# A change to a kernel

A Trainium2 kernel in raw Bass. Each change is traced through the code before it is run; then its result is given, and at the end why.

## The inputs

From the reference program:

~~~python
D_MODEL = 1024
BATCH = 1
SEQ = 512
DEPTH = 2
DEC_BATCH = 8
DEC_SEQ = 1
PAST_LEN = 2048
PAGE_SIZE = 128
N_MIXERS = 2
N_GMLP = (DEPTH + 1) // 2
N_ATT = DEPTH // 2
CHUNK = 128
GMLP_WIDTH = 2 * D_MODEL
GMLP_GROUPS = 8
GMLP_GROUP_DIM = GMLP_WIDTH // GMLP_GROUPS
N_HEADS = 16
HEAD_DIM = D_MODEL // N_HEADS
N_KV_HEADS = 4
GROUP = N_HEADS // N_KV_HEADS
IDX_HEADS = 8
IDX_DIM = 64
TOPK_MAX = 256
Q_BLOCK = 128
ROPE_THETA = 10000.0
IDX_SCALE = (IDX_DIM ** -0.5) * (IDX_HEADS ** -0.5)
ATT_SIZES = (N_HEADS * HEAD_DIM, N_KV_HEADS * HEAD_DIM, N_KV_HEADS * HEAD_DIM,
             IDX_HEADS * IDX_DIM, IDX_DIM, IDX_HEADS)
ATT_PROJ = sum(ATT_SIZES)
PEER_HEADS = 8
N_KEYS = 128
N_EXPERTS = N_KEYS * N_KEYS
PEER_TOPK = 16
PEER_KEY_DIM = 256
PEER_HALF = PEER_KEY_DIM // 2
PEER_BLOCK = 128
EPS = 1e-6
kernel_name = "gmlp_dsa_peer_hybrid_step"
~~~

The reference program's inputs, by name, type and shape:

~~~text
x_prompt: float32 [1, 512, 1024]
x_sample: float32 [8, 1, 1024]
cache_k: float32 [1, 160, 128, 4, 64]
cache_v: float32 [1, 160, 128, 4, 64]
cache_idx_k: float32 [1, 160, 128, 64]
page_table: int32 [8, 16]
norm_mix_g: float32 [2, 1024]
norm_ffn_g: float32 [2, 1024]
gmlp_w_in: float32 [1, 1024, 4096]
gmlp_v_g: float32 [1, 2048]
gmlp_w_s: float32 [1, 8, 128, 128]
gmlp_b_s: float32 [1, 8, 128]
gmlp_w_out: float32 [1, 2048, 1024]
att_w_in: float32 [1, 1024, 2120]
att_q_norm_g: float32 [1, 64]
att_k_norm_g: float32 [1, 64]
att_idx_k_norm_g: float32 [1, 64]
att_w_out: float32 [1, 1024, 1024]
peer_w_q: float32 [2, 1024, 2048]
peer_sub_k1: float32 [2, 128, 128]
peer_sub_k2: float32 [2, 128, 128]
peer_u: float32 [2, 16384, 1024]
peer_v: float32 [2, 16384, 1024]
~~~

## The kernel

This version passes the check below. Parts that the changes do not touch are left out, as marked.

~~~python
import math
from contextlib import ExitStack
import numpy as np
import concourse.bass as bass
from concourse import mybir
F32 = mybir.dt.float32
F32R = mybir.dt.float32r
BF16 = mybir.dt.bfloat16
U32 = mybir.dt.uint32
I32 = mybir.dt.int32
ALU = mybir.AluOpType
ACT = mybir.ActivationFunctionType
AX = mybir.AxisListType.X
P = 128
D = 1024
KC = D // P
TP, TS = 512, 8
T = TP + TS
HT = T // 2
NB = 5
BLOCK = [(b * P, P) for b in range(4)] + [(TP, TS)]
# ... lines 22 to 25 left out
NHEAD, NKV, HD, IH = 16, 4, 64, 8
PH, NK, TOPK = 8, 128, 16
# ... lines 28 to 36 stand in the diff
          ("att", 20), ("ao", 8), ("q1", HTN), ("s1", NK), ("y1", NK)]
BASE = {}
N_SLABS = 0
for _name, _n in PHASES:
    BASE[_name] = N_SLABS
    N_SLABS += _n
LEN = dict(PHASES)
DVE_TILES = {}
_t = 0
for _name, _n in PHASES:
    DVE_TILES[_name] = _t
# ... lines 48 to 52 left out
        self.at = 0
    def up(self, by=1):
        self.at = self.at + by
        return by
# ... lines 57 to 73 left out
def build(nc, a, outs, layers=2):
    LAST_L = layers - 1
    stop_slab = N_SLABS if layers == 2 else BASE["att"]
    es = ExitStack()
    with es:
        def sem(name):
            return es.enter_context(nc.semaphore(name))
        START = 16512
        def at(name, shape, dt, offset):
            assert offset + int(np.prod(shape[1:])) * mybir.dt.size(dt) <= 212800, (name, offset)
            return nc.alloc_sbuf_tensor_at(name, shape, dt, offset=START + offset)
        place = [0]
        def sb(name, shape, dt=F32):
            t = at(name, shape, dt, place[0])
            place[0] += (int(np.prod(shape[1:])) * mybir.dt.size(dt) + 31) // 32 * 32
            return t
        x = sb("x", [P, KC, T])
        h_at = place[0]
        h_hi = sb("h_hi", [P, KC, T], F32R)
        h_lo = sb("h_lo", [P, KC, T], F32R)
# ... lines 94 to 97 left out
        ident = sb("ident", [P, P])
        ones = sb("ones", [P, P])
        gains = sb("gains", [P, 4, KC])
# ... lines 101 to 106 stand in the diff
        rms = sb("rms", [P, T])
        rstd = sb("rstd", [P, T])
        top = place[0]
        def region(start=None):
            p = [top if start is None else start]
            def take(name, shape, dt=F32):
                t = at(name, shape, dt, p[0])
                p[0] += (int(np.prod(shape[1:])) * mybir.dt.size(dt) + 31) // 32 * 32
                take.end = p[0]
                return t
            take.end = p[0]
            return take
        take = region()
# ... lines 120 to 138 left out
        take = region()
# ... lines 140 to 151 left out
        topd = take("topd", [P, PH, TOPK])
        topp = take("topp", [P, PH, TOPK], U32)
        row = take("row", [P, 2, PH, TOPK], U32)
# ... lines 155 to 162 stand in the diff
        topvS = take("topvS", [P, 1, TOPK])
        topdS = take("topdS", [P, 1, TOPK])
        toppS = take("toppS", [P, 1, TOPK], U32)
# ... lines 166 to 169 left out
        expert = take("expert", [P, TOPK], U32)
# ... lines 171 to 186 stand in the diff
        workS = at("workS", [P, 2, P], F32, rms_at + 1024)
        cworkS = at("cworkS", [P, 1, TOPK * TOPK], F32, rms_at + 1024)
# ... lines 189 to 201 stand in the diff
        qi_at = take.end
# ... lines 203 to 234 left out
        take = region(max(after_tiles, again_take.end))
# ... lines 236 to 269 left out
        tied = at("tied", [P, SK], F32, h_at)
# ... lines 271 to 278 stand in the diff
        loaded, x_loaded = sem("loaded"), sem("x_loaded")
# ... lines 280 to 289 left out
        dve_step, act_step = sem("dve_step"), sem("act_step")
        gate_exp_in, gate_exp_done = sem("gate_exp_in"), sem("gate_exp_done")
        route_done, routeT_done = sem("route_done"), sem("routeT_done")
        slotT_done, hot_done, gate_mm = sem("slotT_done"), sem("hot_done"), sem("gate_mm")
        gate_taken = sem("gate_taken")
        gate_stored = [sem(f"gate_stored{r}") for r in range(2)]
        act_stored = [sem(f"act_stored{r}") for r in range(2)]
        group_loaded = [sem(f"group_loaded{r}") for r in range(2)]
        y_mult, y_hi_done, y_lo_done = sem("y_mult"), sem("y_hi_done"), sem("y_lo_done")
        qS_done, s_sc_done, s_sc_taken = sem("qS_done"), sem("s_sc_done"), sem("s_sc_taken")
        h_rows_done, h_rows_taken = sem("h_rows_done"), sem("h_rows_taken")
        s_gate_in, s_gate_done, expert_done = sem("s_gate_in"), sem("s_gate_done"), sem("expert_done")
# ... lines 302 to 307 stand in the diff
        rms_h_done, rope_done = sem("rms_h_done"), sem("rope_done")
# ... lines 309 to 327 left out
                "k": lambda j: kT2[:, j, :], "v": lambda j: vA[:, j, :], "q": lambda j: qA[:, j, :]}
# ... lines 329 to 335 stand in the diff
            def load(n, r):
                sp.dma_start(raw[r][:], a["slabs"][n].rearrange("p (c m) -> p c m", c=KC)).then_inc(
                    raw_loaded[r], 16)
            sp.dma_start(x[:], a["xT"]).then_inc(x_loaded, 16)
            for r in range(4):
                load(r, r)
            def next_load(q, r):
                sp.wait_ge(hi_done, q * 4 + (r - 3))
                sp.wait_ge(lo_done, q * 4 + (r - 3))
# ... lines 345 to 349 left out
            def peer_loads(l, last):
                q0 = BASE[f"s{l}"] // 4
                H0 = l * 2 * NG
                done = [0]
                def step(q, r):
                    next_load(q + (q0 + 1), r)
                    n = q * 4 + r
                    sp.wait_ge(acc_free_act, n + (l * NK + 3))
                    sp.dma_start(act_d[l][n], gelu[:, r % 2, :]).then_inc(act_stored[r % 2], 16)
                def steps(count):
                    with sp.Fori(done[0] // 4, (done[0] + count) // 4, 1) as q:
                        for r in range(4):
                            step(q, r)
                    done[0] += count
                def store_gates(chunk, cpar, taken):
# ... lines 365 to 379 stand in the diff
                return sp.value_load(table[0:1, bass.ds(b * PAGES + u * UNIT + j, 1)], min_val=0, max_val=NPOOL - 1)
            loads(4, BASE["s0"] + 4)
            peer_loads(0, min(stop_slab, BASE["ao"] + 4))
            if layers == 2:
                sp.wait_ge(att_loaded, 16 * N_ATT)
                with sp.Fori(0, NU, 1) as u:
                    for b in range(0, TS, 2):
                        sp.wait_ge(unit_used, u * TS + (b + 1))
                        for j in range(UNIT):
                            sp.dma_start(unit[b % 4][:, j, :], a["ck"][bass.ds(page(b, u, j), 1)].squeeze(0)).then_inc(
# ... lines 390 to 399 left out
        def _(pe):
            def slab(n, r, par, m_hi, m_lo, start=True, stop=True, free=None, made=None):
# ... lines 402 to 414 left out
                last.then_inc(slab_done, 1)
            def dense(n, r, par, m_hi, m_lo, free, made=None):
                pe.wait_ge(hi_done, n + 1)
                pe.wait_ge(lo_done, n + 1)
# ... lines 419 to 425 stand in the diff
            def norm(k):
# ... lines 427 to 491 left out
                def steps(i, made=None):
                    for r in range(4):
                        slab(i + (BASE[phase] + r), r % 2, r % 2, hh, hl,
                             free=(acc_free_dve, i + (DVE_TILES[phase] + r + 1)), made=made if r == 0 else None)
# ... lines 496 to 499 left out
            def peer(l):
                base = BASE[f"s{l}"]
                done = [0]
                def s_slab(i, k):
                    dense(i + (base + k), k % 2, k % 2, hh, hl, free=(acc_free_act, i + (ACT_TILES[f"s{l}"] + k + 1)))
                def s_only(count):
                    with pe.Fori(done[0], done[0] + count, 2) as i:
                        s_slab(i, 0)
                        s_slab(i, 1)
                    done[0] += count
# ... lines 510 to 518 left out
                H0 = l * 2 * NG
                pe.wait_ge(acc_free_dve, DVE_TILES[f"q{l}"] + HTN + 2)
                pe.wait_ge(subk_loaded, 16 * (l + 1))
                pe.wait_ge(qS_done, l + 1)
                for j in range(2):
                    last = pe.matmul(acc[0:SR, 1, 0, j * P:(j + 1) * P], qS[:, j, :], subk[:, 2 * l + j, :],
                                     start=True, stop=True)
                last.then_inc(s_sc_done, 1)
                for c in range(KC):
                    last = pe.transpose(acc[0:SR, c // 4, 1, (c % 4) * P:(c % 4 + 1) * P], hS[:, c, :], ident[:])
                last.then_inc(h_rows_done, 1)
                for b, (t0, w) in enumerate(BLOCK[:NDB]):
                    B = l * NDB + b
                    if b == 3:
                        pe.wait_ge(v_sum_done, l + 1)
                        pe.wait_ge(h_rows_taken, l + 1)
                        for c in range(KC):
                            last = pe.matmul(acc[:, 0, 1, c * TS:(c + 1) * TS], v_sum[0:SR, c * P:(c + 1) * P],
                                             sel_t[:], start=True, stop=True)
                        last.then_inc(s_y_done, 1)
                    if b:
                        pe.wait_ge(gate_taken, 2 * (H0 + b * P // HG) + 2)
                        pe.wait_ge(slotT_done, B)
# ... lines 542 to 548 left out
                        pe.wait_ge(s_sc_taken, l + 1)
# ... lines 550 to 564 stand in the diff
                def y_group(j, par):
                    for c in range(GRP):
                        m_hi = lambda k: y_hi[par][:, k, :]
                        m_lo = lambda k: y_lo[par][:, k, :]
                        if c == 0:
# ... lines 570 to 578 stand in the diff
                n_rot = [0]
                D0 = DVE_TILES["att"]
# ... lines 581 to 757 left out
        def _(act):
# ... lines 759 to 767 left out
            def ahead(q, r, last=False):
                if not last:
                    split(q + 1 if r == 3 else q, (r + 1) % 4)
# ... lines 771 to 782 left out
            act.dma_start(ident[:], a["ident"]).then_inc(loaded, 16)
            act.dma_start(iota[:], a["iota"]).then_inc(loaded, 16)
            act.dma_start(vgain[:], a["vgain"].partition_broadcast(P)).then_inc(loaded, 16)
            act.dma_start(mbias[:].rearrange("p g t -> p (g t)"), a["mbias"].partition_broadcast(P)).then_inc(loaded, 16)
            act.dma_start(wsT[:], a["wsT"]).then_inc(loaded, 16)
            act.dma_start(wdiag[:], a["wdiag"]).then_inc(loaded, 16)
            act.dma_start(subk[:, 0:2, :], a["subk"][:, 0:2, :]).then_inc(subk_loaded, 16)
            act.dma_start(subk[:, 2:4, :], a["subk"][:, 2:4, :]).then_inc(subk_loaded, 16)
# ... lines 791 to 796 stand in the diff
            def v_steps(q, first):
                for r in range(4):
                    ahead(q, r)
# ... lines 800 to 836 left out
            def plain(phase, last=False):
                q0 = BASE[phase] // 4
                with act.Fori(q0, q0 + LEN[phase] // 4, 1) as q:
                    for r in range(4):
                        ahead(q, r)
# ... lines 842 to 844 left out
            def peer(l):
                q0 = BASE[f"s{l}"] // 4
                B0 = BASE[f"s{l}"]
                done = [0]
                H0 = l * 2 * NG
                def s_step(q, r):
                    ahead(q + q0, r)
                    n = q * 4 + r
# ... lines 853 to 859 stand in the diff
                            s_step(q, r)
                    done[0] += count
                def take_gates(half, cpar, hpar, w=HG):
                    for q in range(2):
                        act.wait_ge(gate_mm, half * 2 + q + 1)
                        t0 = hpar * HG + q * 4
                        act.activation(gout[cpar][:, :, t0:t0 + 4].rearrange("p i t -> p t i"),
                                       misc[:, q, :].rearrange("p (t i) -> p t i", t=4),
                                       ACT.Copy).then_inc(gate_taken, 1)
                J = NK // GRP
                W0 = l * NK
                def load_group(j, par):
                    act.dma_start(abuf[par][:], act_d[l][bass.ds(j * GRP, GRP)].rearrange("i p t -> p i t")).then_inc(
                        group_loaded[par], 16)
                    act.dma_start(gbuf[par][:], gate_d[l][:, :, bass.ds(j * GRP, GRP), :].rearrange(
# ... lines 875 to 886 stand in the diff
                for b, (t0, w) in enumerate(BLOCK[:NDB]):
                    B = l * NDB + b
                    for j in range(4):
                        act.wait_ge(score_done, 4 * B + j + 1)
                        act.activation(sc[0:w, 4 * j:4 * j + 4, :].rearrange("p k i -> p (k i)"),
                                       misc[0:w, j, :], ACT.Copy).then_inc(score_taken, 1)
                    if b == 0:
                        act.wait_ge(h_rows_done, l + 1)
                        act.activation(h_rows[0:SR].rearrange("p (k d) -> p k d", k=2), acc[0:SR, :, 1, :],
                                       ACT.Copy).then_inc(h_rows_taken, 1)
                    if b == 2:
                        act.wait_ge(dots_done, l + 1)
                        act.activation(dot_act[0:SR], dot[0:SR], ACT.Gelu_apprx_tanh).then_inc(dot_act_done, 1)
                    s_only(8)
                    if b == 1:
                        act.wait_ge(s_gate_in, l + 1)
                        act.activation(routeS[0:SR, 2], topdS[0:SR], ACT.Exp).then_inc(s_gate_done, 1)
                    act.wait_ge(gate_exp_in, B + 1)
# ... lines 905 to 917 stand in the diff
                            if r % 2 == 0:
# ... lines 919 to 958 stand in the diff
                n_norm = [0]
# ... lines 960 to 1088 left out
        def _(dve):
# ... lines 1090 to 1240 left out
            def sample_dot(l, k):
# ... lines 1242 to 1246 left out
                dve.tensor_tensor_reduce(out=v_sum[0:SR], in0=rows[k % 2][0:SR], in1=h_rows[0:SR], scale=1.0, scalar=0.0,
                                         op0=ALU.mult, op1=ALU.add, accum_out=dot[0:SR, k:k + 1]).then_inc(rows_used, 1)
            def sample_value(l, k):
# ... lines 1250 to 1252 left out
                if k == 0:
                    dve.tensor_scalar(v_sum[0:SR], rows[0][0:SR], weight, None, ALU.mult).then_inc(rows_used, 1)
                else:
# ... lines 1256 to 1261 stand in the diff
                for t in range(HG):
                    dve.tensor_scalar(hot1[par][:, t, :], iota[:], idxT[:, 0, t0 + t:t0 + t + 1], None, ALU.is_equal)
                    last = dve.tensor_scalar(hot_gate[par][:, t, :], iota[:], idxT[:, 1, t0 + t:t0 + t + 1],
                                             gateT[:, t0 + t:t0 + t + 1], ALU.is_equal, ALU.mult)
                last.then_inc(hot_done, 1)
            def peer(l):
# ... lines 1268 to 1272 left out
                H0 = l * 2 * NG
# ... lines 1274 to 1280 left out
                for b, (t0, w) in enumerate(BLOCK[:NDB]):
# ... lines 1282 to 1285 left out
                    if b == 1:
                        dve.wait_ge(s_gate_done, l + 1)
                        shares(SR, 1, routeS, gsumS).then_inc(dve_step, step.up())
                    if b == 2:
                        dve.wait_ge(dot_act_done, l + 1)
                        dve.tensor_tensor(dot_act[0:SR], dot_act[0:SR], routeS[0:SR, 2, 0], ALU.mult).then_inc(
# ... lines 1292 to 1338 stand in the diff
                dve.wait_ge(att_loaded, 16 * N_ATT)
# ... lines 1340 to 1558 left out
        def _(pool):
# ... lines 1560 to 1565 left out
            def ahead(q, r, last=False):
                if not last:
                    split(q + 1 if r == 3 else q, (r + 1) % 4)
            def plain(q0, count):
                with pool.Fori(q0, q0 + count, 1) as q:
                    for r in range(4):
                        ahead(q, r)
# ... lines 1573 to 1584 left out
            def peer(l):
                q0 = BASE[f"s{l}"] // 4
                done = 0
                def fetch(of, l, k, j):
                    if j >= 2:
                        pool.wait_ge(rows_used, j - 1)
                    pool.indirect_dma_start(out=rows[k % 2][0:SR, :], out_offset=None, in_=a[f"{of}{l}"],
                                            in_offset=bass.IndirectOffsetOnAxis(ap=expert[0:SR, k:k + 1], axis=0)).then_inc(
# ... lines 1593 to 1600 stand in the diff
                    plain(q0 + done // 4, 2)
# ... lines 1602 to 1607 left out
                    done += 4
                    for r in range(P // HG):
                        ahead(q0 + (done + r) // 4, r % 4)
# ... lines 1611 to 1640 stand in the diff
                for dst, src in ((cosT, "cos"), (sinT, "sin"), (rot, "rot"), (headones, "headones"), (again, "again"),
# ... lines 1642 to 1648 left out
                def scale(s):
# ... lines 1650 to 1701 left out
def layout(i, layers=2):
# ... lines 1703 to 1718 left out
    arrays = {
# ... lines 1720 to 1729 left out
        "wcaus": (s <= t).astype(f),
# ... lines 1731 to 1736 stand in the diff
        arrays[f"v{l}"] = np.asarray(i["peer_v"])[l]
# ... lines 1738 to 1782 left out
~~~

## The check

Each version is built for the chip and then run in the instruction-level simulator with its race detector on. The run must end, and the outputs must be finite and agree with the reference within bounds. A version can fail by a data race, a semaphore race, a deadlock, NaN or inf, wrong values, a read of memory that it has not written, or a refusal by the build. The simulator fills memory that was never written with NaN and refuses most reads of bytes that still belong to an earlier tile.

## Change 1, to the kernel above

~~~diff
--- before.py
+++ after.py
@@ -28,9 +28,12 @@
 HTN = 2 * PH
 SLOTS = PH * TOPK
 TG = 16
-NG = TP // TG
+ND = 448
+NSG = (TP - ND) // TG
+NG = ND // TG
 NDB = TP // P
 SR = PH * TS
+RB = 4
 GRP = 8
 LOW = -3.0e38
 PHASES = [("v_in", VT), ("u_in", VT), ("w_out", VT), ("q0", HTN), ("s0", NK), ("y0", NK),
@@ -101,6 +104,7 @@
         iota = sb("iota", [P, P])
         subk = sb("subk", [P, 4, P])
         sel_t = sb("sel_t", [SR, TS])
+        sel_p = sb("sel_p", [P, TG])
         ms_at = place[0]
         ms = sb("ms", [P, T])
         rms_at = place[0]
@@ -155,8 +159,6 @@
         rowf = take("rowf", [P, 2, PH, TOPK])
         route = take("route", [P, 3, PH, TOPK])
         gsum = take("gsum", [P, 2, PH])
-        idxT = take("idxT", [P, 2, TP])
-        gateT = take("gateT", [P, TP])
         keyvS = take("keyvS", [P, 2, TOPK])
         keyiS = take("keyiS", [P, 2, TOPK], U32)
         keyfS = take("keyfS", [P, 2, TOPK])
@@ -171,16 +173,27 @@
         dot = take("dot", [P, TOPK])
         dot_act = take("dot_act", [P, TOPK])
         qS = take("qS", [P, 2, SR])
+        idxT = take("idxT", [P, 2, ND])
+        gateT = take("gateT", [P, ND])
         y_tail = take.end
-        gelu = take("gelu", [P, 2, TP])
+        gelu = take("gelu", [P, 2, ND])
+        gates_at = take.end
         HG = TG // 2
         hot1 = [take(f"hot1_{r}", [P, HG, P]) for r in range(2)]
         hot_gate = [take(f"hot_gate{r}", [P, HG, P]) for r in range(2)]
         gout = [take(f"gout{r}", [P, P, TG]) for r in range(2)]
-        rows_at = take.end
+        gates_end = take.end
         rows = [take(f"rows{r}", [P, D]) for r in range(2)]
         h_rows = take("h_rows", [P, D])
         v_sum = take("v_sum", [P, D])
+        h_sp = at("h_sp", [P, KC, NSG * TG], F32, take.end - 2 * 4 * D)
+        v_out = v_sum
+        routeP = take("routeP", [P, NSG, 3, TOPK])
+        expertP = take("expertP", [P, NSG, TOPK], U32)
+        dotP = take("dotP", [P, TOPK])
+        dot_actP = take("dot_actP", [P, TOPK])
+        weightP = take("weightP", [P, TOPK])
+        hSP = at("hSP", [P, KC, P], F32, ms_at)
         hS = at("hS", [P, KC, SR], F32, ms_at)
         scS = at("scS", [P, 2, P], F32, rms_at)
         candS = at("candS", [P, 1, TOPK, TOPK], F32, rms_at)
@@ -189,13 +202,16 @@
         hotS = at("hotS", [P, 1, TOPK, TOPK], F32, rms_at + 1024)
         take = region()
         abuf, gbuf = [None] * 2, [None] * 2
-        abuf[0], gbuf[0] = take("abuf0", [P, GRP, TP]), take("gbuf0", [P, NG, GRP, TG])
+        abuf[0], gbuf[0] = take("abuf0", [P, GRP, ND]), take("gbuf0", [P, NG, GRP, TG])
         assert take.end <= sc_at
-        y_hi = [take("y_hi0", [P, GRP, TP], F32R), h_hi]
-        y_lo = [take("y_lo0", [P, GRP, TP], F32R), h_lo]
+        y_hi = [take("y_hi0", [P, GRP, ND], F32R), h_hi]
+        y_lo = [take("y_lo0", [P, GRP, ND], F32R), h_lo]
+        rows_p = rows + [take("rows_p2", [P, D])]
         assert take.end <= y_tail
-        abuf[1], gbuf[1] = take("abuf1", [P, GRP, TP]), take("gbuf1", [P, NG, GRP, TG])
-        assert take.end <= rows_at
+        take = region(gates_at)
+        abuf[1], gbuf[1] = take("abuf1", [P, GRP, ND]), take("gbuf1", [P, NG, GRP, TG])
+        rows_p.append(take("rows_p3", [P, D]))
+        assert take.end <= gates_end
         take = region()
         kiT = take("kiT", [P, T])
         wiT = take("wiT", [P, T])
@@ -271,8 +287,9 @@
         assert h_take.end <= h_at + 2 * 4 * KC * T
         acc = es.enter_context(nc.psum_tensor("acc", [P, 2, 2, 512], F32))
         misc = es.enter_context(nc.psum_tensor("misc", [P, 4, 512], F32))
-        act_d = [nc.dram_tensor(f"act_d{l}", [NK, P, TP], F32).ap() for l in range(2)]
+        act_d = [nc.dram_tensor(f"act_d{l}", [NK, P, ND], F32).ap() for l in range(2)]
         gate_d = [nc.dram_tensor(f"gate_d{l}", [NG, P, NK, TG], F32).ap() for l in range(2)]
+        route_d = [nc.dram_tensor(f"route_d{l}", [NSG, TG, 3, PH, TOPK], F32).ap() for l in range(2)]
         raw_loaded = [sem(f"raw_loaded{r}") for r in range(4)]
         hi_done, lo_done, slab_done = sem("hi_done"), sem("lo_done"), sem("slab_done")
         acc_free_dve, acc_free_act = sem("acc_free_dve"), sem("acc_free_act")
@@ -302,6 +319,11 @@
         rows_loaded = [sem(f"rows_loaded{r}") for r in range(2)]
         rows_used, dots_done, dot_act_done = sem("rows_used"), sem("dots_done"), sem("dot_act_done")
         v_sum_done, s_y_done, s_y_added = sem("v_sum_done"), sem("s_y_done"), sem("s_y_added")
+        p_route_stored, p_route_loaded, p_expert_done = sem("p_route_stored"), sem("p_route_loaded"), sem("p_expert_done")
+        p_hS_done, p_h_rows_done = sem("p_hS_done"), sem("p_h_rows_done")
+        p_rows_loaded = [sem(f"p_rows_loaded{r}") for r in range(RB)]
+        p_rows_used, p_act_done = sem("p_rows_used"), sem("p_act_done")
+        p_v_out_done, p_y_done, p_y_added = sem("p_v_out_done"), sem("p_y_done"), sem("p_y_added")
         stored = sem("stored")
         att_loaded, sqh_done, traw_done = sem("att_loaded"), sem("sqh_done"), sem("traw_done")
         hs_done, hs_taken, rot_done = sem("hs_done"), sem("hs_taken"), sem("rot_done")
@@ -329,7 +351,10 @@
         oS_tok_done, oS_turned = sem("oS_tok_done"), sem("oS_turned")
         ra_done, ra_used, rrms_done, rrms_used = sem("ra_done"), sem("ra_used"), sem("rrms_done"), sem("rrms_used")
         block = es.enter_context(nc.Block())
-        N_CONST = 9
+        TAIL = 2 * TOPK - 8
+        Y_FIRST = 2 * TOPK - TAIL
+        STEPS_OF = [min(P, ND - b * P) // HG for b in range(NDB)]
+        N_CONST = 10
         N_ATT = 13
         @block.sync
         def _(sp):
@@ -365,15 +390,27 @@
                     sp.wait_ge(gate_taken, taken)
                     sp.dma_start(gate_d[l][chunk], gout[cpar][:]).then_inc(gate_stored[cpar], 16)
                 for b in range(4):
-                    steps(12)
+                    if b < 3:
+                        steps(12)
+                    else:
+                        steps(8)
+                        sp.wait_ge(route_done, l * NDB + 4)
+                        sp.dma_start(route_d[l].rearrange("g t k h s -> (g t) k h s"),
+                                     route[P - NSG * TG:P]).then_inc(p_route_stored, 16)
+                        steps(4)
+                        sp.wait_ge(p_route_stored, 16 * (l + 1))
+                        for g in range(NSG):
+                            for h in range(PH):
+                                sp.dma_start(routeP[h * TG:(h + 1) * TG, g], route_d[l][g, :, :, h]).then_inc(
+                                    p_route_loaded, 16)
                     q1 = done[0] // 4
-                    with sp.Fori(q1, q1 + P // HG // 4, 1) as q:
+                    with sp.Fori(q1, q1 + STEPS_OF[b] // 4, 1) as q:
                         for r in range(4):
                             step(q, r)
                             if r % 2:
                                 half = q * 4 + (b * P // HG - 4 * q1 + r + H0)
                                 store_gates(q * 2 + (b * P // TG - 2 * q1 + r // 2), r // 2, half * 2 + 4)
-                    done[0] += P // HG
+                    done[0] += STEPS_OF[b]
                 steps(NK - done[0])
                 loads(BASE[f"s{l}"] + NK + 4, last)
             def page(b, u, j):
@@ -419,7 +456,7 @@
                 pe.wait_ge(*free)
                 for c in range(KC):
                     for w, m in ((w_hi[r], m_hi), (w_hi[r], m_lo), (w_lo[r], m_hi)):
-                        last = pe.matmul(acc[:, par, 0, :], w[:, c, :], m(c)[:, 0:TP],
+                        last = pe.matmul(acc[:, par, 0, 0:ND], w[:, c, :], m(c)[:, 0:ND],
                                          start=c == 0 and w is w_hi[r] and m is m_hi,
                                          stop=c == KC - 1 and w is w_lo[r])
                 last.then_inc(slab_done, 1)
@@ -550,15 +587,33 @@
                     s_only(12)
                     pe.wait_ge(route_done, B + 1)
                     pe.wait_ge(score_taken, 4 * (B + 1))
+                    wd = min(w, ND - t0)
                     for k in range(3):
-                        last = pe.transpose(misc[:, 2, k * P:k * P + w],
-                                            route[0:w, k].rearrange("p h k -> p (h k)"), ident[0:w, 0:w])
+                        last = pe.transpose(misc[:, 2, k * P:k * P + wd],
+                                            route[0:wd, k].rearrange("p h k -> p (h k)"), ident[0:wd, 0:wd])
                     last.then_inc(routeT_done, 1)
-                    with pe.Fori(0, P // HG, 4) as i:
+                    with pe.Fori(0, STEPS_OF[b], 4) as i:
                         for r in range(4):
                             s_slab(i, done[0] + r)
                             gates(i + (H0 + b * P // HG + r), r % 2)
-                    done[0] += P // HG
+                    done[0] += STEPS_OF[b]
+                def group_h(g):
+                    pe.wait_ge(p_hS_done, l * NSG + g + 1)
+                    if g == 0:
+                        pe.wait_ge(s_y_added, l + 1)
+                    else:
+                        pe.wait_ge(p_rows_used, (l * NSG + g - 1) * 2 * TOPK + TOPK)
+                    for c in range(KC):
+                        last = pe.transpose(acc[:, c // 4, 1, (c % 4) * P:(c % 4 + 1) * P], hSP[:, c, :], ident[:])
+                    last.then_inc(p_h_rows_done, 1)
+                def group_y(g):
+                    pe.wait_ge(p_v_out_done, l * NSG + g + 1)
+                    for c in range(KC):
+                        last = pe.matmul(misc[:, 2, c * TG:(c + 1) * TG], v_out[:, c * P:(c + 1) * P], sel_p[:],
+                                         start=True, stop=True)
+                    last.then_inc(p_y_done, 1)
+                s_only(2)
+                group_h(0)
                 s_only(NK - done[0])
                 base = BASE[f"y{l}"]
                 W0 = l * NK
@@ -570,9 +625,14 @@
                             pe.wait_ge(y_lo_done, j * GRP + (W0 + GRP))
                         dense(j * GRP + (base + c), c % 2, c % 2, m_hi, m_lo,
                               free=(acc_free_dve, j * GRP + (DVE_TILES[f"y{l}"] + c + 1)))
-                with pe.Fori(0, NK // GRP, 2) as j:
-                    y_group(j, 0)
-                    y_group(j + 1, 1)
+                for g in range(NSG):
+                    if g + 1 < NSG:
+                        group_h(g + 1)
+                    y_group(4 * g, 0)
+                    y_group(4 * g + 1, 1)
+                    group_y(g)
+                    y_group(4 * g + 2, 0)
+                    y_group(4 * g + 3, 1)
             def attention():
                 base = BASE["att"]
                 norm_at = [0]
@@ -791,6 +851,7 @@
             act.dma_start(wcaus[:], a["wcaus"]).then_inc(loaded, 16)
             act.dma_start(weye[:], a["weye"]).then_inc(loaded, 16)
             act.dma_start(sel_t[:], a["sel_t"]).then_inc(loaded, 16)
+            act.dma_start(sel_p[:], a["sel_p"]).then_inc(loaded, 16)
             split(0, 0, first=True)
             act.wait_ge(x_loaded, 48)
             norm(0, None)
@@ -853,7 +914,7 @@
                     par = r % 2
                     act.wait_ge(slab_done, n + (B0 + 1))
                     act.wait_ge(act_stored[par], (q * 2 + (l * NK // 2 + r // 2 + 1)) * 16)
-                    act.activation(gelu[:, par, :], acc[:, par, 0, :], ACT.Gelu_apprx_tanh).then_inc(acc_free_act, 1)
+                    act.activation(gelu[:, par, :], acc[:, par, 0, 0:ND], ACT.Gelu_apprx_tanh).then_inc(acc_free_act, 1)
                 def s_only(count):
                     with act.Fori(done[0] // 4, (done[0] + count) // 4, 1) as q:
                         for r in range(4):
@@ -875,12 +936,13 @@
                         "n p i t -> p n i t")).then_inc(group_loaded[par], 16)
                 def load_first():
                     for par in range(2):
-                        act.wait_ge(act_stored[par], (l * NK // 2 + GRP // 2 + 1) * 16)
+                        act.wait_ge(act_stored[par], (l * NK // 2 + 2 * GRP // 2 + 1) * 16)
                         act.wait_ge(gate_stored[par], ((l + 1) * NG // 2 + 1) * 16)
                     load_group(0, 0)
+                    load_group(1, 1)
                 def hi_part(j, c, par):
                     act.wait_ge(y_mult, j * GRP + (W0 + c + 1))
-                    act.activation(y_hi[par][:, c, 0:TP], abuf[par][:, c, :], ACT.Copy).then_inc(y_hi_done, 1)
+                    act.activation(y_hi[par][:, c, 0:ND], abuf[par][:, c, :], ACT.Copy).then_inc(y_hi_done, 1)
                 act.wait_ge(s_sc_done, l + 1)
                 act.activation(scS[0:SR], acc[0:SR, 1, 0, 0:2 * P].rearrange("p (s i) -> p s i", s=2),
                                ACT.Copy).then_inc(s_sc_taken, 1)
@@ -905,13 +967,15 @@
                     act.activation(route[0:w, 2], topd[0:w], ACT.Exp).then_inc(gate_exp_done, 1)
                     s_only(4)
                     act.wait_ge(routeT_done, B + 1)
-                    act.activation(idxT[:, :, t0:t0 + w], misc[:, 2, 0:2 * P].rearrange("p (k t) -> p k t", k=2)[:, :, 0:w],
+                    wd = min(w, ND - t0)
+                    act.activation(idxT[:, :, t0:t0 + wd],
+                                   misc[:, 2, 0:2 * P].rearrange("p (k t) -> p k t", k=2)[:, :, 0:wd],
                                    ACT.Copy).then_inc(act_step, step.up())
                     act.wait_ge(act_step, step.at)
-                    act.activation(gateT[:, t0:t0 + w], misc[:, 2, 2 * P:2 * P + w], ACT.Copy).then_inc(slotT_done, 1)
+                    act.activation(gateT[:, t0:t0 + wd], misc[:, 2, 2 * P:2 * P + wd], ACT.Copy).then_inc(slotT_done, 1)
                     C0 = b * P // TG
                     q1 = done[0] // 4
-                    with act.Fori(q1, q1 + P // HG // 4, 1) as q:
+                    with act.Fori(q1, q1 + STEPS_OF[b] // 4, 1) as q:
                         for r in range(4):
                             s_step(q, r)
                             cpar = r // 2
@@ -919,40 +983,43 @@
                                 act.wait_ge(gate_stored[cpar], (q + (C0 // 2 - q1 + 1 + l * NG // 2)) * 16)
                             half = q * 4 + (C0 * 2 - 4 * q1 + r + H0)
                             take_gates(half, cpar, r % 2)
-                    done[0] += P // HG
+                    done[0] += STEPS_OF[b]
+                def group_act(g):
+                    act.wait_ge(p_rows_used, (l * NSG + g) * 2 * TOPK + TOPK)
+                    act.activation(dot_actP[:], dotP[:], ACT.Gelu_apprx_tanh).then_inc(p_act_done, 1)
+                def group_out(g):
+                    act.wait_ge(p_rows_used, (l * NSG + g + 1) * 2 * TOPK)
+                    if g:
+                        act.wait_ge(p_y_done, l * NSG + g)
+                    act.activation(v_out[:].rearrange("p (k d) -> p k d", k=2), misc[:, 0:2, :], ACT.Copy).then_inc(
+                        p_v_out_done, 1)
                 s_only(8)
                 load_first()
-                s_only(4)
-                assert NK - done[0] == 4
+                s_only(NK - 4 - done[0])
                 q = done[0] // 4
                 for r in range(4):
                     s_step(q, r)
-                    if r >= 2:
-                        for c in range(GRP // 2):
-                            hi_part(0, (r - 2) * GRP // 2 + c, 0)
-                for par in range(2):
-                    act.wait_ge(act_stored[par], ((l + 1) * (NK // 2) + 1) * 16)
-                for par in range(2):
-                    act.wait_ge(gate_stored[par], ((l + 1) * NG // 2 + 1) * 16)
-                act.wait_ge(hot_done, H0 + 2 * NG)
-                load_group(1, 1)
+                    if r == 0:
+                        group_act(0)
+                    for c in range(2 * r, 2 * r + 2):
+                        hi_part(0, c, 0)
                 yq0 = BASE[f"y{l}"] // 4
-                def y_group(jh, par, last):
-                    j = jh * 2 + par
-                    if last < 2:
-                        act.wait_ge(y_lo_done, j * GRP + (W0 + GRP))
-                        load_group(j + 2, par)
+                for j in range(J):
+                    par = j % 2
+                    if 0 < j < J - 1:
+                        act.wait_ge(y_lo_done, W0 + j * GRP)
+                        load_group(j + 1, 1 - par)
                     for c in range(GRP):
-                        ahead(j * 2 + (yq0 + c // 4), c % 4, last=(l == LAST_L and last == 3 and c == GRP - 1))
-                        if last < 3:
+                        n = j * GRP + c
+                        ahead(yq0 + n // 4, n % 4, last=l == LAST_L and n == NK - 1)
+                        if j + 1 < J:
                             if c == 0:
                                 act.wait_ge(slab_done, j * GRP + BASE[f"y{l}"])
                             hi_part(j + 1, c, 1 - par)
-                with act.Fori(0, J // 2 - 1, 1) as jh:
-                    y_group(jh, 0, 0)
-                    y_group(jh, 1, 0)
-                y_group(J // 2 - 1, 0, 2)
-                y_group(J // 2 - 1, 1, 3)
+                        if n % 32 == Y_FIRST % 32 + TOPK and n // 32 < NSG - 1:
+                            group_act(n // 32 + 1)
+                        if n % 32 == Y_FIRST % 32 + 1 and n // 32 < NSG:
+                            group_out(n // 32)
             def attention():
                 base = BASE["att"]
                 q0 = base // 4
@@ -1256,6 +1323,44 @@
                     dve.wait_ge(rows_used, j)
                     dve.scalar_tensor_tensor(v_sum[0:SR], rows[k % 2][0:SR], weight, v_sum[0:SR], ALU.mult,
                                              ALU.add).then_inc(rows_used, 1)
+            def group_rows(l, g):
+                if g:
+                    dve.wait_ge(p_h_rows_done, l * NSG + g)
+                dve.tensor_copy(hSP[:].rearrange("p c (h t) -> p c h t", h=PH),
+                                h_sp[:, :, g * TG:(g + 1) * TG].unsqueeze(2).to_broadcast([P, KC, PH, TG])).then_inc(
+                    p_hS_done, 1)
+            def group_dot(l, g, k):
+                i = l * NSG * 2 * TOPK + g * 2 * TOPK + k
+                if k == 0:
+                    dve.wait_ge(p_h_rows_done, l * NSG + g + 1)
+                dve.wait_ge(p_rows_loaded[i % RB], 16 * (i // RB + 1))
+                row = rows_p[i % RB]
+                dve.tensor_tensor_reduce(out=row[:].rearrange("p (k d) -> p k d", k=2), in0=acc[:, :, 1, :],
+                                         in1=row[:].rearrange("p (k d) -> p k d", k=2), scale=1.0, scalar=0.0,
+                                         op0=ALU.mult, op1=ALU.add, accum_out=dotP[:, k:k + 1]).then_inc(p_rows_used, 1)
+            def group_value(l, g, k):
+                i = l * NSG * 2 * TOPK + g * 2 * TOPK + TOPK + k
+                total = misc[:, 0:2, :]
+                if k == 0:
+                    dve.wait_ge(p_act_done, l * NSG + g + 1)
+                    dve.tensor_tensor(weightP[:], dot_actP[:], routeP[:, g, 2], ALU.mult).then_inc(dve_step, step.up())
+                    dve.wait_ge(dve_step, step.at)
+                    if g:
+                        dve.wait_ge(p_v_out_done, l * NSG + g)
+                dve.wait_ge(p_rows_loaded[i % RB], 16 * (i // RB + 1))
+                row = rows_p[i % RB][:].rearrange("p (k d) -> p k d", k=2)
+                if k == 0:
+                    dve.tensor_scalar(total, row, weightP[:, 0:1], None, ALU.mult).then_inc(p_rows_used, 1)
+                else:
+                    dve.wait_ge(p_rows_used, i)
+                    dve.scalar_tensor_tensor(total, row, weightP[:, k:k + 1], total, ALU.mult, ALU.add).then_inc(
+                        p_rows_used, 1)
+            def group_add(l, g):
+                dve.wait_ge(p_y_done, l * NSG + g + 1)
+                t0 = ND + g * TG
+                dve.tensor_tensor(x[:, :, t0:t0 + TG], x[:, :, t0:t0 + TG],
+                                  misc[:, 2, 0:KC * TG].rearrange("p (c t) -> p c t", c=KC), ALU.add).then_inc(
+                    p_y_added, 1)
             def one_hots(half, t0, par, first):
                 if not first:
                     dve.wait_ge(gate_mm, half * 2 - 2)
@@ -1292,47 +1397,79 @@
                             dve_step, step.up())
                         dve.wait_ge(dve_step, step.at)
                     dve.wait_ge(slotT_done, B + 1)
-                    for r in range(w // HG):
+                    if b == 3:
+                        dve.wait_ge(s_y_done, l + 1)
+                        dve.tensor_tensor(x[:, :, TP:T], x[:, :, TP:T],
+                                          acc[:, 0, 1, 0:KC * TS].rearrange("p (c t) -> p c t", c=KC),
+                                          ALU.add).then_inc(s_y_added, 1)
+                        dve.tensor_tensor(h_sp[:], h_hi[:, :, ND:TP].bitcast(F32), h_lo[:, :, ND:TP].bitcast(F32),
+                                          ALU.add).then_inc(dve_step, step.up())
+                        dve.wait_ge(dve_step, step.at)
+                        group_rows(l, 0)
+                    for r in range(STEPS_OF[b]):
                         half = H0 + t0 // HG + r
                         one_hots(half, t0 + r * HG, r % 2, half < 2)
                         if b == 1:
                             sample_dot(l, r)
                         if b == 2:
                             sample_value(l, r)
+                        if b == 3 and r == 3:
+                            dve.wait_ge(p_route_loaded, 16 * NSG * PH * (l + 1))
+                            dve.scalar_tensor_tensor(expertP[:], routeP[:, :, 0], float(NK), routeP[:, :, 1], ALU.mult,
+                                                     ALU.add).then_inc(p_expert_done, 1)
                     if b == 1:
                         dve.wait_ge(rows_used, l * 2 * TOPK + TOPK)
                         dve.sem_inc(dots_done, 1)
                     if b == 2:
                         dve.wait_ge(rows_used, (l + 1) * 2 * TOPK)
                         dve.sem_inc(v_sum_done, 1)
-                dve.wait_ge(s_y_done, l + 1)
-                dve.tensor_tensor(x[:, :, TP:T], x[:, :, TP:T],
-                                  acc[:, 0, 1, 0:KC * TS].rearrange("p (c t) -> p c t", c=KC), ALU.add).then_inc(s_y_added, 1)
                 W0 = l * NK
                 J = NK // GRP
                 GL0 = l * (J // 2)
-                def weigh(j, jh, c, par):
+                def weigh(j, c):
+                    par = j % 2
                     if c == 0:
-                        dve.wait_ge(group_loaded[par], jh * 32 + 32 * (GL0 + 1))
+                        dve.wait_ge(group_loaded[par], 32 * (GL0 + j // 2 + 1))
                     dve.tensor_tensor(abuf[par][:, c, :].rearrange("p (n t) -> p n t", t=TG),
                                       abuf[par][:, c, :].rearrange("p (n t) -> p n t", t=TG),
                                       gbuf[par][:, :, c, :], ALU.mult).then_inc(y_mult, 1)
+                def low_part(j, c):
+                    par = j % 2
+                    dve.wait_ge(y_hi_done, W0 + j * GRP + c + 1)
+                    dve.tensor_tensor(y_lo[par][:, c, 0:ND], abuf[par][:, c, :], y_hi[par][:, c, 0:ND].bitcast(F32),
+                                      ALU.subtract).then_inc(y_lo_done, 1)
+                def sparse(i):
+                    g, k = divmod(i, 2 * TOPK)
+                    if k < TOPK:
+                        group_dot(l, g, k)
+                    else:
+                        group_value(l, g, k - TOPK)
+                    if k == TOPK and g + 1 < NSG:
+                        group_rows(l, g + 1)
+                for i in range(TOPK):
+                    sparse(i)
                 for c in range(GRP):
-                    weigh(0, 0, c, 0)
-                def y_group(jh, par, last):
-                    for c in range(GRP):
-                        j = jh * 2 + par
-                        if not last:
-                            weigh(j + 1, jh + par, c, 1 - par)
-                        dve.wait_ge(slab_done, j * GRP + (BASE[f"y{l}"] + c + 1))
-                        dve.wait_ge(acc_free_dve, j * GRP + (DVE_TILES[f"y{l}"] + c + 2 - GRP + 1))
-                        dve.tensor_tensor(x[:, c, 0:TP], x[:, c, 0:TP], acc[:, c % 2, 0, :],
-                                          ALU.add).then_inc(acc_free_dve, 1)
-                with dve.Fori(0, J // 2 - 1, 1) as jh:
-                    y_group(jh, 0, False)
-                    y_group(jh, 1, False)
-                y_group(J // 2 - 1, 0, False)
-                y_group(J // 2 - 1, 1, True)
+                    weigh(0, c)
+                for c in range(GRP):
+                    sparse(TOPK + c)
+                    low_part(0, c)
+                for n in range(NK):
+                    j, c = divmod(n, GRP)
+                    if j + 1 < J:
+                        if c == 0:
+                            weigh(j + 1, 0)
+                        if c + 1 < GRP:
+                            weigh(j + 1, c + 1)
+                    if TAIL + n < NSG * 2 * TOPK:
+                        sparse(TAIL + n)
+                    if j + 1 < J:
+                        low_part(j + 1, c)
+                    if n % 32 == 18 and n // 32 < NSG:
+                        group_add(l, n // 32)
+                    dve.wait_ge(slab_done, BASE[f"y{l}"] + n + 1)
+                    dve.wait_ge(acc_free_dve, DVE_TILES[f"y{l}"] + n + 2 - GRP + 1)
+                    dve.tensor_tensor(x[:, c, 0:ND], x[:, c, 0:ND], acc[:, c % 2, 0, 0:ND],
+                                      ALU.add).then_inc(acc_free_dve, 1)
             def attention():
                 base = BASE["att"]
                 n_norm, n_rot = [0], [0]
@@ -1593,8 +1730,8 @@
                         rows_loaded[k % 2], 16)
                 for b in range(NDB):
                     if b not in (1, 2):
-                        plain(q0 + done // 4, 3 + P // HG // 4)
-                        done += 12 + P // HG
+                        plain(q0 + done // 4, 3 + STEPS_OF[b] // 4)
+                        done += 12 + STEPS_OF[b]
                         continue
                     j0 = l * 2 * TOPK + (TOPK if b == 2 else 0)
                     of = "u" if b == 1 else "v"
@@ -1611,30 +1748,26 @@
                         if r < TOPK - 2:
                             fetch(of, l, r + 2, j0 + r + 2)
                     done += P // HG
-                plain(q0 + done // 4, (NK - 4 - done) // 4)
-                done = NK - 4
-                W0 = l * NK
-                J = NK // GRP
-                def low_part(j, c, par):
-                    pool.wait_ge(y_hi_done, j * GRP + (W0 + c + 1))
-                    pool.tensor_tensor(y_lo[par][:, c, 0:TP], abuf[par][:, c, :], y_hi[par][:, c, 0:TP].bitcast(F32),
-                                       ALU.subtract).then_inc(y_lo_done, 1)
-                for r in range(4):
-                    ahead(q0 + done // 4, r)
-                    if r >= 2:
-                        for c in range(GRP // 2):
-                            low_part(0, (r - 2) * GRP // 2 + c, 0)
-                yq0 = BASE[f"y{l}"] // 4
-                def y_group(j, par, last):
-                    for c in range(GRP):
-                        ahead(j * 2 + (yq0 + c // 4), c % 4, last=l == LAST_L and last and c == GRP - 1)
-                        if not last:
-                            low_part(j + 1, c, 1 - par)
-                with pool.Fori(0, J - 2, 2) as j:
-                    y_group(j, 0, False)
-                    y_group(j + 1, 1, False)
-                y_group(J - 2, 0, False)
-                y_group(J - 1, 1, True)
+                def group_fetch(i):
+                    g, k = divmod(i, 2 * TOPK)
+                    n = l * NSG * 2 * TOPK + i
+                    if n >= RB:
+                        pool.wait_ge(p_rows_used, n - RB + 1)
+                    of = "u" if k < TOPK else "v"
+                    pool.indirect_dma_start(out=rows_p[n % RB][:], out_offset=None, in_=a[f"{of}{l}"],
+                                            in_offset=bass.IndirectOffsetOnAxis(
+                                                ap=expertP[:, g, k % TOPK:k % TOPK + 1], axis=0)).then_inc(
+                        p_rows_loaded[n % RB], 16)
+                fetched = 0
+                for n in range(done, 2 * NK):
+                    ahead(q0 + n // 4, n % 4, last=l == LAST_L and n == 2 * NK - 1)
+                    if n == done:
+                        pool.wait_ge(p_expert_done, l + 1)
+                        for par in range(2):
+                            pool.wait_ge(gate_stored[par], ((l + 1) * NG // 2 + 1) * 16)
+                    while fetched < min(n - done + 3, NSG * 2 * TOPK):
+                        group_fetch(fetched)
+                        fetched += 1
             peer(0)
             if layers == 2:
                 pool.wait_ge(acc_free_dve, DVE_TILES["att"] + 2)
@@ -1731,6 +1864,7 @@
         "weye": np.eye(TS, dtype=f),
         "subk": keys,
         "sel_t": np.tile(np.eye(TS, dtype=f), (PH, 1)),
+        "sel_p": np.tile(np.eye(TG, dtype=f), (PH, 1)),
     }
     for l in range(layers):
         arrays[f"u{l}"] = np.asarray(i["peer_u"])[l]
~~~

### Trace

1. Inventory, in diff order.
- Constants: ND=448, NSG=4, NG=28, RB=4; 64 prompt tokens leave the dense path.
- SBUF: `sel_p` added; `idxT`, `gateT`, `gelu`, `abuf`, `gbuf`, `y_hi`, `y_lo` narrowed to ND; `h_sp` laid over `h_rows`, `v_out` = `v_sum`, `hSP` over `ms`/`rms`; `rows_p` has four slots; `routeP`, `expertP`, `dotP`, `dot_actP`, `weightP` new.
- DRAM: `act_d` and `gate_d` shrink, `route_d` is new. Semaphores `p_*` are new.
- SP: block 3 splits its steps around a route store and 32 reloads; gate loops use STEPS_OF=[16,16,16,8].
- PE: 448 columns, `group_h` (acc banks 1 and 3 of acc), `group_y` (misc bank 2), unrolled y groups.
- ACT: earlier `load_group(1, 1)`, `group_act`, `group_out`, unrolled y loop, the late act_stored waits gone.
- DVE: group dots, values and adds; it takes over `low_part`.
- Pool: loses `low_part`, gains `group_fetch` among its splits.
- Host: `sel_p` array; N_CONST 9 to 10.

2. Space. Gates area: hot1 8192 + hot_gate 8192 + gout 16384 = 32768 bytes. Over it: abuf1 8*448*4=14336, gbuf1 28*8*16*4=14336, rows_p3 4096, total 32768. `assert take.end <= gates_end` holds exactly. The y tiles end at 28672+28672+4096=61440 past `top`. The old ones ended at 65536 and fitted, and `y_tail` moves down by 6144-5376=768 only, so that assert holds too. The end of the whole region depends on lines left out.

3. Are the overlays live? `h_sp` takes 2048 bytes of `h_rows`, whose last readers are the block 1 dots; DVE writes it in block 3. `rows_p2`, `rows_p3` and `abuf1` cover gate-phase tiles. Both Pool and `load_first` wait for `gate_stored` at ((l+1)*14+1)*16, which is every chunk plus the primed 16. By then hots, gathers and stores have finished. These close.

4. Layout of the routes. `route[64:128]` in block 3 is tokens 448..511. `routeP[h*TG:(h+1)*TG, g]` puts (h,t) at partition 16h+t, `hSP` uses "(h t)", and `sel_p` is eye(16) tiled 8 times. All agree. DVE waits 16*4*8*(l+1), the full count of 32 loads, before computing `expertP`.

5. Operands. `group_dot` has one PSUM input (acc) and one SBUF row. `group_value` reads one PSUM tensor and writes fp32 to misc. The Trainium skill's PSUM page allows at most one PSUM tensor input for VectorE and 4-byte writes. Legal.

6. Step counts. ACT: 28*3+20=104, `s_only(8)` gives 112, `s_only(NK - 4 - done[0])` = 12 gives 124, then steps 124..127. SP: 104 then `steps(24)`. Pool: block 3 runs `plain(.., 5)`, 20 steps, so done=104. They match.

7. Does SP's wait on `route_done` in block 3 block its producers? SP has stored through step 91. ACT runs `s_only(8)` (84..91), then the Exp, and DVE completes the route. Nothing there needs SP's step 92. The reloads come before the gate steps, so DVE's wait at r=3 is also fed. Closed.

8. Steady y phase. DVE uses item i at y step i-24. Item 48 (n=24) waits `p_act_done` 2; ACT issues `group_act(1)` at n=24 and needs p_rows_used 48, met by item 47 at n=23. `group_out(0)` at ACT n=9 needs 32, met at n=7. `group_y(0)` precedes slab 16; `group_add(0)` is at n=18. `group_h(2)` precedes slab 32; its `hSP` was made at n=24. No cycle there.

9. The start of the sparse work remains. The question: can Pool's row fetches, sharing a queue with the lo splits, stall the slab that `group_act(0)` stands behind? Pool: `for n in range(done, 2 * NK)`: `ahead(...)`, then `while fetched < min(n - done + 3, ...)`: `group_fetch(fetched)`. n=104 issues items 0,1,2; n=105 item 3; generally item i at n=i+102. Each waits `p_rows_used, n - RB + 1`, i.e. i-3 in layer 0.
- Item 4, n=106: needs 1, the first dot.
- Item 19, n=121: needs 16, all sixteen dots. Met.
- Item 20, n=122: needs 17, so item 16 must be consumed.

10. What does item 16 need? It is `group_value(l, 0, 0)`, which has `dve.wait_ge(p_act_done, l * NSG + g + 1)` = 1. `p_act_done` is raised only by `group_act`. The first call is in ACT's last s quartet: `s_step(q, r)` then `if r == 0: group_act(0)`, with q=31, hence after step 124. `s_step` contains `act.wait_ge(slab_done, n + (B0 + 1))`, slab 124 of the phase finished.

11. What does slab 124 need? `dense` has `pe.wait_ge(lo_done, n + 1)`. Pool's `ahead(q, r)` at step n splits slab n+1 (`split(q + 1 if r == 3 else q, (r + 1) % 4)`). So slab 124's low half is made by Pool at n=123. The body of Pool's split is left out, but `low_part` was separate and ACT's split is the high half. At n=122 Pool has done `ahead` (slab 123), then stands at item 20's wait.

12. The cycle: Pool at n=122 waits p_rows_used 17; DVE at item 16 waits p_act_done 1; ACT at step 124 waits slab 124; PE waits slab 124's low half; Pool would make it at n=123. Can anything else raise `p_rows_used`? Only the DVE dots and values do, in order, and sixteen have run. Can `group_act(0)` run earlier? ACT's program has it only after that step. The sequence is independent of timing, so it closes on every schedule, in layer 0.

13. Remaining place: the removed act_stored waits. The last s steps wait for (l*64+64)*16, the primed count plus 63 stores per parity. No `act_stored` wait covers the stores of slabs 126 and 127 before `load_group(15, 1)` reads them. The skill's DMA page says only the completion semaphore orders DMAs. This looks like a possible DRAM race, but that load comes at j=14 of the y phase, which execution never reaches.

14. Weighing. The four-engine cycle is certain and is met late in layer 0's s phase. The `act_d` read in doubt lies behind it, where execution does not come. The forecast is a run that stops with Pool, DVE, ACT and PE waiting on each other.

Verdict before the run: it deadlocks (chance of passing: 4 in 100).

### Result

The version deadlocked.

~~~text
DeadlockException: Deadlock detected!
simulate(): machine quiescent with 6 timeline(s) still parked — deadlock:
  Core 0: PL waits for DVE, DVE waits for ACT, ACT waits for PE, PE waits for PL.
  The program has branches, so an instruction said to be still to come may never run.
  Core 0: PL is stuck at I-32273 (RegisterMove, just before kernel.py:1757): p_rows_used (Sem179) is 16 and must be >= 17. DVE I-26263 (TensorScalarPtr, kernel.py:1353) would add 1, but comes 2 instructions after I-26260, where DVE is stuck; 239 more instructions would add to it.
  Core 0: DVE is stuck at I-26260 (TensorTensor, kernel.py:1346): p_act_done (Sem180) is 0 and must be >= 1. ACT I-19863 (Activation, kernel.py:989) would add 1, but comes 2 instructions after I-19860, where ACT is stuck; 7 more instructions would add to it.
  Core 0: ACT is stuck at I-19860 (EventSemaphore, just before kernel.py:917): slab_done (Sem106) is 188 and must be >= 189. PE I-6765 (Matmult, kernel.py:459) adds 1 on each pass of its loop, and PE is stuck in that loop at I-6740; 317 more instructions would add to it.
  Core 0: PE is stuck at I-6740 (RegisterAlu, just before kernel.py:459): lo_done (Sem105) is 188 and must be >= 189. PL I-32277 (TensorTensor, kernel.py:1701) would add 1, but comes 3 instructions after I-32273, where PL is stuck; 367 more instructions would add to it.
  ... the rest is left out
~~~

## Trying a fix

Steps 9 to 12 found it: Pool holds at `p_rows_used` 16 of 17, PE at `lo_done` 188 of 189. Item 20 must follow slab 124's split, so the lookahead shrinks by one. Step 13's `act_d` stores get their `act_stored` waits back.

~~~diff
--- before.py
+++ after.py
@@ -1004,4 +1004,6 @@
                     for c in range(2 * r, 2 * r + 2):
                         hi_part(0, c, 0)
+                for par in range(2):
+                    act.wait_ge(act_stored[par], ((l + 1) * (NK // 2) + 1) * 16)
                 yq0 = BASE[f"y{l}"] // 4
                 for j in range(J):
@@ -1766,5 +1768,5 @@
                         for par in range(2):
                             pool.wait_ge(gate_stored[par], ((l + 1) * NG // 2 + 1) * 16)
-                    while fetched < min(n - done + 3, NSG * 2 * TOPK):
+                    while fetched < min(n - done + 2, NSG * 2 * TOPK):
                         group_fetch(fetched)
                         fetched += 1
~~~

Item 20 now comes at n=123, after `ahead` has split slab 124, so `group_act(0)` can run and free DVE. Item 24 is still issued at n=127, before y step 0 uses it. The restored waits need SP's stores of slabs 126 and 127, which need only splits through n=126; Pool gets there once `low_part(0, 1)` has run. A race in an overlay, or one resting on left-out lines, may still show; a pass is more likely than not. Chance of passing: 70 in 100.

The patched version passed the check.

The run confirms that the deadlock is gone; on a chip, where the patched version was not run, nothing is shown. The smaller lookahead cures the cycle and gives up one fetch of lead in every group. The restored `act_stored` waits passed only together with it, so no run proves their need. They stand earlier than needed: just before `load_group(15, 1)`, at j=14, would serve.

## Why change 1 failed

The deciding rule is in the code: each queue stands at its wait in program order, so a split that comes behind a parked fetch cannot be made. Before the change Pool made no fetch gated on slot reuse in the late s steps, only splits and `low_part`. The counts and waits do not depend on timing, so a chip would hang too (not run).

The trace in hindsight. Steps 9 to 12 decided it. Step 11 rested on Pool's left-out `split` body; the message settles it, since a Pool TensorTensor three instructions further on would add to `lo_done`. Step 2's total end of the region stayed open; that this version built and ran settles it. Step 13's doubt recounts correctly: ACT's last waits of 64*16 in layer 0 cover 63 stores per parity, so slabs 126 and 127 lack a printed `act_stored` wait before `load_group(15, 1)`. The patched version restores that wait. The failing run stopped before that load and the passing run had the wait, so neither shows whether the check would have reported its absence.

To carry over. When a queue that prepares slabs also starts fetches gated on slot reuse, find each fetch whose slot is freed only behind another engine's signal, and check that this signal does not wait, directly or through other queues, for a slab which the queue prepares after that fetch.
